# A change to a kernel

A Trainium2 kernel in raw Bass. Each change is traced through the code before it is run; then its result is given, and at the end why.

## The inputs

From the reference program:

~~~python
D_MODEL = 1024
BATCH = 1
SEQ = 512
DEPTH = 1
CHUNK = 64
Q_BLOCK = 128
N_MEM = 256
HEAD_DIM = 64
A_HEADS = 4
A_QK_DIM = HEAD_DIM
A_V_DIM = 2 * HEAD_DIM
B_HEADS = 8
B_DIM = HEAD_DIM
B_LEFT_CHUNKS = 8
B_BAND = B_LEFT_CHUNKS + 1
REL_CLIP = 128
C_HEADS = 4
C_DIM = 128
D_FF = 2816
ROPE_THETA = 10000.0
EPS = 1e-6
NEG = -1e30
N_BRANCH = 3
A_Q = A_HEADS * 2 * A_QK_DIM
A_V = A_HEADS * A_V_DIM
B_W = B_HEADS * B_DIM
C_W = C_HEADS * C_DIM
BRANCH_W = 512
IN_COLS = 2 * A_Q + A_V + 3 * B_W + C_W
_first_inputs = first_inputs
_narrow_inputs = first_inputs
MEM_LEN = 256
NSA_HEADS = 16
NSA_KV_GROUPS = 4
NSA_HPG = NSA_HEADS // NSA_KV_GROUPS
CMP_LEN = 32
CMP_STRIDE = 16
CMP_HIDDEN = 256
SEL_BLOCK = 64
SEL_TOPK = 8
WINDOW = 512
ROPE_THETA_2 = 500000.0
ROPE_DIM = HEAD_DIM // 4
RNN_WIDTH = D_MODEL
RNN_BLOCKS = 16
RNN_BLOCK_DIM = RNN_WIDTH // RNN_BLOCKS
CONV_WIDTH = 4
RGLRU_C = 8.0
XATTN_HEADS = 4
XATTN_WIDTH = XATTN_HEADS * HEAD_DIM
D_FF_2 = 4 * D_MODEL
def setup_inputs(seed=0):
    out = dict(first_inputs(seed))
    for name, value in second_inputs(seed + 1).items():
        if name != "x":
            out[name + "_2"] = value
    return out
def setup_inputs(seed=0):
    import zlib
    import numpy as np
    out = dict(_drawn_inputs(seed))
    spreads = {}
    factors = {'mem_2': 8.0,
     'g_mix_2': 8.0,
     'w_in_2': 8.0,
     'cmp_pos_k_2': 8.0,
     'cmp_pos_v_2': 64.0,
     'w_cmp_k1_2': 8.0,
     'w_cmp_k2_2': 8.0,
     'w_cmp_v1_2': 8.0,
     'w_cmp_v2_2': 8.0,
     'conv_w_2': 64.0,
     'conv_b_2': 64.0,
     'w_rg_a_2': 64.0,
     'b_rg_a_2': 64.0,
     'w_rg_i_2': 64.0,
     'b_rg_i_2': 64.0,
     'rg_lambda_2': 64.0,
     'g_mem_2': 8.0,
     'w_mem_kv_2': 8.0,
     'w_xo_2': 8.0,
     'w_o_2': 8.0,
     'g_mlp_2': 64.0,
     'g_final_2': 8.062,
     'w_up_2': 6.456,
     'w_down_2': 5.896}
    for name, (base, spread) in spreads.items():
        noise = np.random.default_rng([zlib.crc32(name.encode()), seed]).standard_normal(out[name].shape)
        drawn = base * np.exp(spread * noise) if base else spread * noise
        out[name] = __import__('jax').numpy.asarray(drawn.astype(out[name].dtype))
    for name, factor in factors.items():
        out[name] = (out[name] * factor).astype(out[name].dtype)
    return out
~~~

## The kernel

This version passes the check below. Parts that the changes do not touch are left out, as marked.

~~~python
import math
from contextlib import ExitStack
import numpy as np
import concourse.bass as bass
from concourse import mybir
F32 = mybir.dt.float32
F32R = mybir.dt.float32r
ACT = mybir.ActivationFunctionType
ALU = mybir.AluOpType
AX = mybir.AxisListType
P = 128
T = 512
TT = T // P
D = 1024
DC = D // P
# ... lines 16 to 26 left out
VEC_COLS = {}
# ... lines 28 to 34 left out
):
    VEC_COLS[_name] = (_at, _n)
    _at += _n
NVEC = _at
CST_COLS = {}
_at = 0
for _name, _n in (
    ("ident", 128), ("mask_chunk", 512), ("mask_causal", 512), ("mask_cmp", 128), ("valid", 4),
# ... lines 43 to 48 left out
def shape_constants():
# ... lines 50 to 52 left out
        at, n = CST_COLS[name]
        out[: a.shape[0], at:at + n] = a.reshape(a.shape[0], n)
    put("ident", np.eye(P, dtype=f))
# ... lines 56 to 81 left out
def build(nc, a, out, stop=None):
    ctx = ExitStack()
    with ctx:
        sem = lambda name: ctx.enter_context(nc.semaphore(name))
        top = [16512]
        peak = [0]
        def place(name, shape, dt=F32, at=None):
            size = 4
            for n in shape[1:]:
                size *= n
            off = top[0] if at is None else at
            t = nc.alloc_sbuf_tensor_at(name, shape, dt, offset=off)
            if at is None:
                top[0] += (size + 31) // 32 * 32
                peak[0] = max(peak[0], top[0])
                assert top[0] <= 229344, (name, top[0])
            return t
        xT_at = top[0]
        xT = place("xT", [P, DC, T])
# ... lines 101 to 106 left out
        vec = place("vec", [P, NVEC])
        ones = place("ones", [P, P])
# ... lines 109 to 113 left out
        st = place("st", [P, 96])
        nst = place("nst", [P, 3, TT, 8])
        eps = place("eps", [P, 1])
# ... lines 117 to 122 left out
        sqb = [place(f"sqb{s}", [P, T]) for s in range(2)]
        acc = place("acc", [P, T])
        htmp = [place(f"htmp{s}", [P, T]) for s in range(2)]
        diag = place("diag", [P, TT, P])
# ... lines 127 to 130 left out
        bias = place("bias", [P, T], at=S_at + 8192)
# ... lines 132 to 136 left out
        def V(name, c=0, n=1):
            at, _ = VEC_COLS[name]
            return vec[:, at + c:at + c + n]
        ident = C("ident")
        memx = [place(f"memx{m}", [P, MT, D]) for m in range(2)]
        mH = [place(f"mH{m}", [P, DC, MEM], F32R) for m in range(2)]
        mL = [place(f"mL{m}", [P, DC, MEM], F32R) for m in range(2)]
        tkM = place("tkM", [P, MT, 512])
        xin = place("xin", [P, TT, D], at=top[0])
        assert top[0] + 16384 <= 229344
        top[0] = arena
        gH = place("gH", [P, 16, T], F32R)
# ... lines 149 to 154 stand in the diff
        QZ = [place(f"QZ{s}", [P, T]) for s in range(4)]
        bias2 = [bias, place("bias1", [P, T])]
        bias_raw = place("bias_raw", [P, 2, T], at=arena + 8 * 2048)
        PT_at = top[0]
        PT = [place(f"PT{s}", [P, TT, T]) for s in range(2)]
# ... lines 160 to 214 left out
        ps = [ctx.enter_context(nc.psum_tensor(f"ps{b}", [P, T], F32)) for b in range(8)]
        cst_in, x_in, mem_in = sem("cst_in"), sem("x_in"), sem("mem_in")
        w_raw = [sem(f"w_raw{s}") for s in range(2)]
        w_hi = [sem(f"w_hi{s}") for s in range(2)]
        w_lo = [sem(f"w_lo{s}") for s in range(2)]
        slot0_used = sem("slot0_used")
        mm_full = [sem(f"mm_full{b}") for b in range(8)]
        mm_free = [sem(f"mm_free{b}") for b in range(8)]
        pool_cst = sem("pool_cst")
        dve_step, act_step = sem("dve_step"), sem("act_step")
        sq_ready, sq_used = sem("sq_ready"), sem("sq_used")
        stat_full, sd_ready, diag_ready, rr_full = sem("stat_full"), sem("sd_ready"), sem("diag_ready"), sem("rr_full")
        h_tmp, h_hi, h_lo = sem("h_tmp"), sem("h_hi"), sem("h_lo")
        g_hi, g_lo, g_prod = sem("g_hi"), sem("g_lo"), sem("g_prod")
        tok_sq, tok_red, tok_sd, tok_ready = sem("tok_sq"), sem("tok_red"), sem("tok_sd"), sem("tok_ready")
        turn_full, turn_free = sem("turn_full"), sem("turn_free")
        def rows(w):
            return w.rearrange("(c p) n -> p c n", p=P)
        def cols_of(w, base, step, n=256):
            return lambda i: rows(w)[:, :, bass.ds(i * step + base, n)]
# ... lines 235 to 244 left out
        def tok_stage(name, its, w, c0, step=512):
            src = [lambda i, h=h: rows(w)[:, 4 * h:4 * h + 4, bass.ds(i * step + c0, 512)] for h in range(2)]
# ... lines 247 to 250 left out
        def down_stage(name, its, w, r0, nk):
            src = [lambda i, s=s: rows(w)[:, r0:r0 + nk, bass.ds(i * 256 + 128 * s, 128)] for s in range(2)]
            stage(name, its, src, [(nk, 128)] * 2, (0, 2), [0, 2])
        def ffn_stages(n, wg, wu, wd):
            for half, (c0, its, nk) in enumerate(((0, 6, 12), (1536, 5, 10))):
# ... lines 256 to 262 left out
        for n, name in enumerate(("aq", "ak", "av", "bq", "bk", "bv", "cq")):
# ... lines 264 to 286 left out
        def loop(eng, n, body):
# ... lines 288 to 290 left out
            else:
                with eng.Fori(0, n) as i:
# ... lines 293 to 297 left out
        NORMS = ("ffn1", "mix", "ffn2", "final", "g_mix", "g_mlp", "g_final")
        NORM = {n: j for j, n in enumerate(NORMS)}
        HSET = {n: j for j, n in enumerate(("ffn1", "mix", "y1", "ffn2", "g_mix", "y2", "g_mlp"))}
        GAIN = {"ffn1": "ffn1_norm", "mix": "mix_norm", "ffn2": "ffn2_norm", "final": "final_norm",
                "g_mix": "g_mix", "g_mlp": "g_mlp", "g_final": "g_final"}
        G0, at = {}, 0
# ... lines 304 to 311 left out
        PREP_N = {n: j for j, n in enumerate(("mk", "aq", "ak", "bq", "bk", "cq"))}
        red0, at = {}, 0
# ... lines 314 to 317 left out
        sp_out, spilled, spill_back = sem("sp_out"), sem("spilled"), sem("spill_back")
        cmp_in, rg_in = sem("cmp_in"), sem("rg_in")
        bias_in = [sem(f"bias_in{h}") for h in range(2)]
        z_in = [sem(f"z_in{m}") for m in range(2)]
        xt_ready, x_turned, mem_norm_ready, mem_lo, mem_turned, mem_hi, mem_sd, mem_sq = (sem(x) for x in (
            "xt_ready", "x_turned", "mem_norm_ready", "mem_lo", "mem_turned", "mem_hi", "mem_sd", "mem_sq"))
        o_hi, o_lo, ox_hi, ox_lo, out_copied, out_turned = (sem(x) for x in ("o_hi", "o_lo", "ox_hi", "ox_lo", "out_copied", "out_turned"))
        cmp_rb, cmp_h, cmp_hid, cmp_o, cmp_copied, cmp_rope, cmp_turn = (sem(x) for x in (
            "cmp_rb", "cmp_h", "cmp_hid", "cmp_o", "cmp_copied", "cmp_rope", "cmp_turn"))
        xp_ready, xc_ready, rg_full, rg_sig, rg_u = (sem(x) for x in ("xp_ready", "xc_ready", "rg_full", "rg_sig", "rg_u"))
        lam_sum, lam_exp, y_done, y1_done, y2_done, merged = (sem(x) for x in ("lam_sum", "lam_exp", "y_done", "y1_done", "y2_done", "merged"))
        xp_zero, sp_in, sp_exp, sp_ready = (sem(x) for x in ("xp_zero", "sp_in", "sp_exp", "sp_ready"))
        rg_a, rg_t, rg_m2, rg_mult = (sem(x) for x in ("rg_a", "rg_t", "rg_m2", "rg_mult"))
        out_ready, acc_zero, qz_zero, vc_done, wrg_zero = (sem(x) for x in ("out_ready", "acc_zero", "qz_zero", "vc_done", "wrg_zero"))
        attn_at = {}
        atc = [0, 0, 0, 0]
        for n, its, steps, turns, maps, groups in (("A", 2, 16, 8, 2, 2), ("B", 4, 8, 8, 4, 1), ("C", 2, 8, 8, 2, 2),
                                                   ("N0", 2, 36, 36, 18, 2), ("N1", 2, 36, 36, 18, 2),
                                                   ("X", 2, 8, 8, 4, 1)):
            staged0 = attn_at[last]["stage0"] + attn_at[last]["its"] if attn_at else 0
            attn_at[n] = dict(its=its, n=steps, S0=atc[0], T0=atc[1], M0=atc[2], O0=atc[3], turns=turns, maps=maps, groups=groups, stage0=staged0)
            last = n
# ... lines 340 to 346 stand in the diff
        S_RING, T_RING, PV_RING, O_RING = 4, 2, 3, 2
        def load_tile(sp, S, i, s):
            nk, nc_ = S["shp"][s]
            dst = wraw[s][:, 0:nk * nc_].rearrange("p (c n) -> p c n", c=nk)
            sp.dma_start(dst, S["src"][s](i)).then_inc(w_raw[s], 16)
        block = ctx.enter_context(nc.Block())
        @block.sync
        def _(sp):
            sp.dma_start(cst[:, :], a["cst"]).then_inc(cst_in, 16)
            sp.dma_start(vec[:, :], a["vec"]).then_inc(cst_in, 16)
            for m, name in enumerate(("mem", "mem_2")):
# ... lines 358 to 372 left out
        def pool_squares(pool, j, first=False):
            pool.wait_ge(sq_ready, 8 * j + 1)
            pool.memset(acc[:, :], 0.0).then_inc(acc_zero, 1)
            pool.wait_ge(acc_zero, j + 1)
            with pool.Fori(0, DC // 2) as i:
                for s in range(2):
                    pool.wait_ge(sq_ready, i * 2 + (8 * j + s + 1))
                    pool.wait_ge(sq_used, i * 2 + (8 * j + s + 2))
                    pool.tensor_tensor(acc[:, :], acc[:, :], sqb[s][:, :], ALU.add).then_inc(sq_used, 1)
        @block.gpsimd
        def _(pool):
            pool.memset(ones[:, :], 1.0).then_inc(pool_cst, 1)
            pool.memset(eps[:, :], EPS).then_inc(pool_cst, 1)
            pool.memset(kcT[:, :, :], 0.0).then_inc(pool_cst, 1)
            pool.memset(vcp[:, :, :], 0.0).then_inc(pool_cst, 1)
            pool.memset(diag[:, 0, 0:2], 0.0).then_inc(sq_used, 2)
            pool_squares(pool, 0)
            if stop == "mk": return
            pool_squares(pool, 1)
            for z in range(4):
                half = slice(64, 128) if z % 2 == 0 else slice(0, 64)
                pool.wait_ge(sq_used, 2 + 16) if z == 0 else pool.wait_ge(qz_zero, z)
                pool.memset(QZ[z][half, :], 0.0).then_inc(qz_zero, 1)
            if stop in ("aq", "ak", "av", "bq"): return
            for h in range(8 + 2):
                if h >= 2:
# ... lines 399 to 403 left out
                    pool.wait_ge(bias_in[h % 2], 16 * (h // 2))
                    pool.tensor_tensor(b[:, :], bias_raw[:, h % 2, :], C("mask_chunk"), ALU.add).then_inc(bias_ready, 1)
                if h < 8:
                    if h >= 2:
                        pool.wait_ge(bias_ready, h - 1)
# ... lines 409 to 418 stand in the diff
                pool.dma_start(w2c[:, m, :, :], a[f"w_cmp_{n}2_2"][0].rearrange("(c p) n -> p c n", p=P)).then_inc(cmp_in, 16)
            for m in range(2):
                for g in range(4):
                    pool.wait_ge(mm_free[2 * m + g // 2], 1 + stages["kc"]["m0"][2 * m + g // 2] + 1)
                    src = kcv[64 * (g % 2):64 * (g % 2) + 64, 2 * m + g // 2, :]
# ... lines 424 to 429 left out
            for m, n in enumerate("ai"):
# ... lines 431 to 445 left out
            pool.dma_start(xT[:, :, :].rearrange("p c t -> p (c t)"), spill).then_inc(spill_back, 16)
            if stop == "wo2": return
            pool_squares(pool, NORM["g_mlp"])
            pool_squares(pool, NORM["g_final"])
        class Order:
            def __init__(self, eng, sem_):
                self.eng, self.sem, self.n, self.i, self.per = eng, sem_, 0, None, 0
            def __call__(self, ins):
                ins.then_inc(self.sem, 1)
                self.n += 1
                self.eng.wait_ge(self.sem, self.n if self.i is None else self.i * self.per + self.n)
            def loop(self, n, per, body):
# ... lines 458 to 462 left out
                else:
                    at = self.n
                    with self.eng.Fori(0, n) as i:
# ... lines 466 to 491 left out
        def step_of(kind, t):
            if kind == "A":
                return t // 8, t % 2, (t % 8) // 2
            if kind == "N":
                pair, x = t // 18, (t % 18) // 2
                return 2 * pair + t % 2, "c" if x == 0 else "s" if x < 5 else "w", (x - 1) % 4 if x else 0
# ... lines 498 to 592 left out
        def act_attention(act, name, o_to):
# ... lines 594 to 596 left out
            def body(i):
                for slot in range(A["n"] + lag - 1):
                    if slot < A["n"]:
# ... lines 600 to 605 left out
                        else:
# ... lines 607 to 609 left out
                            act.activation(S_of(kind, t)[:, 0:n], S_of(kind, t)[:, 0:n], ACT.Exp, bias=st[:, 8 + t % 4:9 + t % 4],
                                           scale=-1.0, accum_out=st[:, 12 + t % 4:13 + t % 4]).then_inc(s_exp, 1)
# ... lines 612 to 653 left out
        def dve_attention(dve, order, name, stage_in, mask_of, gate_of=None):
            kind = name[0]
            A = attn_at[name]
            def body(i):
                stage_in(i)
                for slot in range(A["n"] + 1):
                    if slot < A["n"]:
# ... lines 661 to 665 left out
                        if m == "c":
                            order(dve.tensor_tensor(s_[:, 0:n], ps[4 + t % 4][:, 0:n], C("mask_cmp"), ALU.add))
                            v = s_[:, 0:n].rearrange("p (q k) -> p q k", q=TT)
                            order(dve.tensor_reduce(st[:, 32:36], v, AX.X, ALU.max))
                            dve.tensor_tensor(v, v, st[:, 32:36].unsqueeze(2).broadcast_to([P, TT, NC32]), ALU.subtract).then_inc(s_masked, 1)
                        else:
                            if kind == "B" and qt == 0:
                                dve.wait_ge(bias_ready, i * 2 + (h + 1))
                            dve.sem_inc(s_taken, 1)
                            neg_max = st[:, 8 + t % 4:9 + t % 4]
                            scored = dve.tensor_tensor_reduce(s_[:, 0:n], ps[4 + t % 4][:, 0:n], mask_of(t, n), -1.0,
                                                              0.0 if m == "w" and qt < TT - 1 else 3e38, ALU.add, ALU.min, neg_max)
                            if m == "w" and qt == TT - 1:
                                order(scored)
                                order(dve.tensor_scalar(st[:, 52 + t % 4:53 + t % 4], neg_max, 0.0, None, ALU.min))
# ... lines 681 to 683 left out
                    if t >= 0:
# ... lines 685 to 689 left out
                        if m == "c":
                            v = s_[:, 0:n].rearrange("p (q k) -> p q k", q=TT)
                            order(dve.tensor_reduce(st[:, 36:40], v, AX.X, ALU.add))
                            order(dve.reciprocal(st[:, 40:44], st[:, 36:40]))
                            order(dve.tensor_tensor(st[:, 44:48], st[:, 40:44], gate_of(i, h, m, None), ALU.mult))
                            dve.tensor_tensor(v, v, st[:, 44:48].unsqueeze(2).broadcast_to([P, TT, NC32]), ALU.mult).then_inc(s_norm, 1)
                        else:
                            if m == "w":
                                order(dve.scalar_tensor_tensor(st[:, 12 + c:13 + c], st[:, 48 + c:49 + c], C("pads")[:, qt:qt + 1],
                                                               st[:, 12 + c:13 + c], ALU.mult, ALU.add))
                            order(dve.reciprocal(st[:, 16 + c:17 + c], st[:, 12 + c:13 + c]))
                            if kind == "A" and m == 1:
                                order(dve.tensor_tensor(st[:, 16 + c:17 + c], st[:, 16 + c:17 + c], gs[:, 3:4], ALU.mult))
                                dve.scalar_tensor_tensor(s_[:, 0:n], s_[:, 0:n], st[:, 16 + c:17 + c], S_of(kind, t - 1)[:, 0:n],
                                                         ALU.mult, ALU.add).then_inc(s_norm, 1)
                            elif kind == "N":
                                dve.tensor_scalar(s_[:, 0:n], s_[:, 0:n], st[:, 16 + c:17 + c], gate_of(i, h, m, qt),
                                                  ALU.mult, ALU.mult).then_inc(s_norm, 1)
                            else:
                                dve.tensor_scalar(s_[:, 0:n], s_[:, 0:n], st[:, 16 + c:17 + c], None, ALU.mult).then_inc(s_norm, 1)
# ... lines 710 to 720 left out
        def pe_cols(pe, S, banks, rh, rl, ready, n=T, fresh=False):
            def body(i, chunks_outside=False):
                for s in range(2):
# ... lines 724 to 729 left out
                    if chunks_outside and s == 0:
                        for b in banks[s]:
                            pe.wait_ge(mm_free[b], free_before(S, b, i))
                        for kc in range(nk):
                            ready(pe, s, kc)
                            for g, b in enumerate(banks[s]):
# ... lines 736 to 739 left out
                    for g, b in enumerate(banks[s]):
# ... lines 741 to 746 left out
            if fresh:
# ... lines 748 to 751 left out
                else:
                    with pe.Fori(1, S["its"]) as i:
# ... lines 754 to 756 left out
        def pe_toks(pe, S, i, lh, ll, ready, tiles=TT, fresh=False):
            for s in range(2):
                pe.wait_ge(w_lo[s], i + (S["k0"] + 1))
                outside = fresh and s == 0
                for n in range(4 * tiles):
# ... lines 762 to 767 left out
                    a_, b_ = lh[:, kc, t * P:(t + 1) * P], ll[:, kc, t * P:(t + 1) * P]
                    wh, wl = whi[s][:, k * 512:(k + 1) * 512], wlo[s][:, k * 512:(k + 1) * 512]
                    mm = mm3(pe, ps[t][:, :], a_, b_, wh, wl, kc == 0, kc == 7)
# ... lines 771 to 774 left out
        def pe_norm(pe, name):
            j = NORM[name]
            pe.wait_ge(sq_used, 2 + 8 * (j + 1))
            for q in range(TT):
                mm = pe.matmul(ps[4][:, q:q + 1], acc[:, q * P:(q + 1) * P], ones[:, 0:1], start=True, stop=True)
# ... lines 780 to 785 stand in the diff
                pe.wait_ge(mm_free[1], free_after(stages["m2"], 1, 0))
            elif name == "oa":
                pe.wait_ge(oa_ready, 4)
            else:
                pe.wait_ge(tok_ready, t0 + tiles)
            for c in range(nchunks):
                if c0 + c >= 4:
                    pe.wait_ge(turn_free, c0 + c - 3)
                for t in range(tiles):
                    mm = pe.transpose(ps[4 + (c0 + c) % 4][:, t * P:(t + 1) * P], cols(t, c), ident)
                mm.then_inc(turn_full, 1)
        def hset_ready(name):
            j = HSET[name]
            def ready(pe, s, kc):
                if s == 0 or kc >= 4:
                    pe.wait_ge(h_lo, 8 * j + kc + 1)
# ... lines 802 to 821 left out
        def pv_a(i, m, src, ob):
            for q in range(TT):
                for kc in range(q + 1):
                    mm = nc.tensor.matmul(ob[:, q * P:(q + 1) * P], src[:, kc, q * P:(q + 1) * P],
                                          Vt[:, kc, bass.ds((i * 2 + m) * P, P)], start=kc == 0, stop=kc == q)
# ... lines 827 to 852 left out
        def pe_compress(pe):
# ... lines 854 to 869 left out
            for aa in range(2):
                mm = pe.transpose(ps[6][:, 256 + aa * NC32:256 + aa * NC32 + NCMP],
                                  kct[:, 2 * aa:2 * aa + 2, :].rearrange("p g d -> p (g d)"), ident[0:NCMP, 0:NCMP])
# ... lines 873 to 882 left out
        def _(pe):
            pe.wait_ge(cst_in, 32)
            pe.wait_ge(x_in, 32)
            for c in range(DC):
                if c >= 2:
                    pe.wait_ge(xt_ready, c - 1)
                for t in range(TT):
                    mm = pe.transpose(ps[6 + c % 2][:, t * P:(t + 1) * P], xin[:, t, c * P:(c + 1) * P], ident)
                mm.then_inc(x_turned, 1)
            for m in range(2):
                pe.wait_ge(mem_norm_ready, m + 1)
                for c in range(0, DC, 2):
# ... lines 895 to 897 left out
                    for d in range(2):
                        for t in range(MT):
                            mm = pe.transpose(ps[n % 4][:, (2 * d + t) * P:(2 * d + t + 1) * P],
                                              memx[m][:, t, (c + d) * P:(c + d + 1) * P], ident)
# ... lines 902 to 914 left out
            pe_norm(pe, "ffn1")
            if stop == "up10": return
            pe_ffn(pe, 1, "ffn1")
            pe_norm(pe, "mix")
# ... lines 919 to 946 left out
                        pe_.wait_ge(o_lo, 4 * n + kc + 1)
                pe_cols(pe, stages[f"gate{n}"], QUAD,
                        lambda i, s, kc, n=n: hH[:, kc, :] if s == 0 else oH[n % 2][:, kc, :],
                        lambda i, s, kc, n=n: hL[:, kc, :] if s == 0 else oL[n % 2][:, kc, :], ready)
            pe_cols(pe, stages["wo"], QUAD, hh, hl, hset_ready("y1"), fresh=True)
# ... lines 952 to 959 stand in the diff
            pe_compress(pe)
            if stop == "xr": return
            pe_cols(pe, stages["xr"], QUAD, hh, hl, no_wait)
            pe_rg(pe)
# ... lines 964 to 989 left out
            for t in range(TT):
                mm = pe.transpose(ps[3][:, t * 48:(t + 1) * 48], ngT[:, t * P:(t + 1) * P], ident[0:48, 0:48])
# ... lines 992 to 1015 left out
            pe_norm(pe, "g_mlp")
# ... lines 1017 to 1019 left out
            pe_norm(pe, "g_final")
            for c in range(DC):
                pe.wait_ge(h_tmp, 8 * 6 + c + 1)
                if c >= 2:
                    pe.wait_ge(out_copied, c - 1)
                for t in range(TT):
                    mm = pe.transpose(ps[6 + c % 2][:, t * P:(t + 1) * P], htmp[c % 2][:, t * P:(t + 1) * P], ident)
                mm.then_inc(out_turned, 1)
        def act_norm_scale(act, name):
            j = NORM[name]
            act.wait_ge(stat_full, j + 1)
            act.activation(st[:, 0:4], ps[4][:, 0:4], ACT.Sqrt, bias=eps[:, 0:1], scale=1.0 / D).then_inc(sd_ready, 1)
        def act_hset(act, name, src_ready, src):
            j = HSET[name]
            for c in range(DC):
                src_ready(c)
                act.activation(hH[:, c, :], src(c), ACT.Copy).then_inc(h_hi, 1)
        def act_norm(act, name):
            act_norm_scale(act, name)
            j = NORM[name]
            act_hset(act, name, lambda c: act.wait_ge(h_tmp, 8 * j + c + 1), lambda c: htmp[c % 2][:, :])
        def act_sq(act, j, c, i=0):
            act.wait_ge(sq_used, i * 2 + (8 * j + c + 1))
            act.activation(sqb[c % 2][:, :], xT[:, i * 2 + c, :], ACT.Square).then_inc(sq_ready, 1)
        def act_ffn_up(act, n, half):
            S = stages[f"up{n}{half}"]
            g0 = G0[f"{n}{half}"]
            def body(i):
# ... lines 1048 to 1050 left out
                    act.activation(act_t[g][:, :], ps[g][:, :], ACT.Silu).then_inc(mm_free[g], 1)
                act_split(act, S, 0, i)
                for g in range(2):
                    act.wait_ge(mm_free[2 + g], free_after(S, 2 + g, i))
                    act.activation(gH[:, i * 2 + g, :], prod[g][:, :], ACT.Copy).then_inc(g_hi, 1)
# ... lines 1056 to 1067 stand in the diff
                body(S["its"] - 1)
            else:
                loop(act, S["its"], body)
        def act_quad(act, name, evac, after=None):
            S = stages[name]
# ... lines 1073 to 1081 left out
        def act_tok_norm(act, name, tiles, heads, tkb):
# ... lines 1083 to 1085 left out
            act.wait_ge(sq_used, 2 + 8 * (1 if name == "mk" else NORM["mix"] + 1))
            for t in range(tiles):
# ... lines 1088 to 1090 left out
                act.activation(sqb[t % 2][:, :], ps[t][:, :], ACT.Square).then_inc(tok_sq, 1)
# ... lines 1092 to 1094 left out
            for t in range(tiles):
                act.wait_ge(tok_red, r0 + t + 1)
                act.activation(nst[:, 1, t, 0:heads], nst[:, 0, t, 0:heads],
                               ACT.Sqrt, bias=eps[:, 0:1], scale=heads / 512.0).then_inc(tok_sd, 1)
            if name == "cq":
                act_split(act, S, 1, 0)
        def act_turned(act, name, n, dst, scale=1.0, w=T):
            _, c0 = PREP[name]
            for c in range(n):
                act.wait_ge(turn_full, c0 + c + 1)
                act.activation(dst(c), ps[4 + (c0 + c) % 4][:, 0:w], ACT.Copy, scale=scale).then_inc(turn_free, 1)
# ... lines 1106 to 1112 left out
        def _(act):
# ... lines 1114 to 1117 left out
            for m in range(2):
                for t in range(MT):
                    order(act.activation(prod_junk[:, 0:D], memx[m][:, t, :], ACT.Square, accum_out=st[:, 64 + 2 * m + t:65 + 2 * m + t]))
                act.activation(st[:, 68 + 2 * m:70 + 2 * m], st[:, 64 + 2 * m:66 + 2 * m], ACT.Sqrt, bias=eps[:, 0:1], scale=1.0 / D).then_inc(mem_sd, 1)
            for c in range(DC):
                act.wait_ge(xt_ready, c + 1)
                act_sq(act, 0, c)
# ... lines 1125 to 1127 left out
            for m in range(2):
                for c in range(DC):
                    n = 4 * m + c // 2
                    act.wait_ge(mem_turned, n + 1)
                    act.activation(mH[m][:, c, :], ps[n % 4][:, (c % 2) * MEM:(c % 2 + 1) * MEM], ACT.Copy,
                                   scale=V("mem_norm" if m == 0 else "g_mem", c)).then_inc(mem_hi, 1)
# ... lines 1134 to 1138 left out
            act_turned(act, "mk", 4, lambda c: mkT[:, c, :], V("c_k"), MEM)
# ... lines 1140 to 1147 left out
            act_norm(act, "ffn1")
            if stop == "up10": return
            for half in range(2):
                act_ffn_up(act, 1, half)
                act_down(act, f"dn1{half}", NORM["mix"] if half else None)
            act.wait_ge(lam_sum, 1)
            act.activation(lamw[:, 2:4], lamw[:, 0:2], ACT.Exp).then_inc(lam_exp, 1)
            act_norm(act, "mix")
            if stop == "aq": return
            for n, name in enumerate(("aq", "ak")):
# ... lines 1158 to 1167 left out
            act.activation(oas[:, 1, :, :], oas[:, 0, :, :], ACT.Sqrt, bias=eps[:, 0:1], scale=1.0 / P).then_inc(oa_sd, 1)
            for n, name in enumerate(("bq", "bk")):
# ... lines 1170 to 1177 left out
            act_turned(act, "bk", 4, lambda c: KT[:, c, :], V("b_k"))
# ... lines 1179 to 1193 left out
            for n in range(3):
                S = stages[f"gate{n}"]
                def body(i, S=S, n=n):
                    for g in range(2):
                        act.wait_ge(mm_full[g], full(S, g, i))
                        act.wait_ge(mm_free[2 + g], free_before(S, 2 + g, i))
                        act.activation(sg[g][:, :], ps[g][:, :], ACT.Sigmoid,
                                       bias=vec[:, bass.ds(i * 2 + (VEC_COLS["b_gate"][0] + 8 * n + g), 1)]).then_inc(mm_free[g], 1)
# ... lines 1202 to 1206 left out
            j = HSET["y1"]
            def y_ready(c):
                act.wait_ge(y_done, c + 1)
            act_hset(act, "y1", y_ready, lambda c: y[:, c, :])
            def resid_evac(name, j):
                S = stages[name]
                def evac(i, b):
                    act.wait_ge(mm_free[b], free_after(S, b, i))
                    act.wait_ge(sq_used, 8 * j + 4 * i + b + 1)
                    act.activation(sqb[b % 2][:, :], xT[:, 4 * i + b, :], ACT.Square).then_inc(sq_ready, 1)
                return evac
            act_quad(act, "wo", resid_evac("wo", NORM["ffn2"]))
            if stop == "up20": return
            act_norm(act, "ffn2")
            for half in range(2):
# ... lines 1222 to 1231 stand in the diff
            act_quad(act, "gr", lambda i, b: act.activation(gg[:, 4 * i + b, :], ps[b][:, :], ACT.Gelu_apprx_tanh).then_inc(mm_free[b], 1))
            for m in range(2):
                for hc in range(2):
                    act.wait_ge(cmp_h, 2 * m + hc + 1)
# ... lines 1236 to 1254 left out
            act.activation(sp8[:, 1, :], sp8[:, 0, :], ACT.Exp, scale=-1.0).then_inc(sp_exp, 1)
            for c in range(DC):
                for m, (t, n) in enumerate(((rg, "b_rg_a"), (gi, "b_rg_i"))):
                    act.wait_ge(rg_full, 2 * c + m + 1)
                    act.activation(t[:, c, :], ps[4 + 2 * (c % 2) + m][:, :], ACT.Sigmoid, bias=V(n, c)).then_inc(rg_sig, 1)
            act.wait_ge(sp_ready, 1)
            act.wait_ge(rg_sig, 16)
            for c in range(DC):
                act.activation(av[:, c, :], rg[:, c, :], ACT.Exp, scale=sp8[:, 6, c:c + 1]).then_inc(rg_a, 1)
                act.wait_ge(rg_a, c + 1)
                act.activation(rg[:, c, :], rg[:, c, :], ACT.Tanh, scale=sp8[:, 7, c:c + 1]).then_inc(rg_t, 1)
# ... lines 1266 to 1273 left out
            for c in range(DC):
                act.wait_ge(rg_m2, c + 1)
                act.activation(rg[:, c, :], rg[:, c, :], ACT.Sqrt).then_inc(rg_mult, 1)
# ... lines 1277 to 1284 left out
            for n, name in enumerate(("ksv", "kwv")):
# ... lines 1286 to 1295 left out
            for g in range(2):
                act.wait_ge(mm_full[g], full(S, g, 0))
                act.activation(qx[:, g, :], ps[g][:, :], ACT.Copy, scale=0.125).then_inc(mm_free[g], 1)
# ... lines 1299 to 1321 left out
            act_hset(act, "y2", lambda c: act.wait_ge(y2_done, c + 1), lambda c: yacc[:, c, :])
            if stop == "wo2": return
            act.wait_ge(spill_back, 16)
            act_quad(act, "wo2", resid_evac("wo2", NORM["g_mlp"]))
            act_norm(act, "g_mlp")
            for half in range(2):
# ... lines 1328 to 1343 left out
                act_down(act, f"md{half}", NORM["g_final"] if half else None)
# ... lines 1345 to 1348 left out
        def dve_norm_scale(dve, order, name):
            j = NORM[name]
            dve.wait_ge(sd_ready, j + 1)
            order(dve.reciprocal(st[:, 4:8], st[:, 0:4]))
            dve.tensor_tensor(diag[:, :, :], ident.unsqueeze(1).broadcast_to([P, TT, P]),
                              st[:, 4:8].unsqueeze(2).broadcast_to([P, TT, P]), ALU.mult).then_inc(diag_ready, 1)
            dve.wait_ge(rr_full, j + 1)
        def dve_lo(dve, j, c, src):
            dve.wait_ge(h_hi, 8 * j + c + 1)
# ... lines 1358 to 1363 stand in the diff
                    if c >= 2:
                        dve.wait_ge(h_lo, 8 * j + c - 1)
                    dve.scalar_tensor_tensor(htmp[c % 2][:, :], xT[:, c, :], V(GAIN[name], c), ps[5][:, :],
                                             ALU.mult, ALU.mult).then_inc(h_tmp, 1)
                if c:
                    dve_lo(dve, j, c - 1, htmp[(c - 1) % 2][:, :])
# ... lines 1370 to 1383 left out
        def dve_down(dve, key, scale):
            S = stages[key]
            def body(i):
                for s in range(2):
                    dve.wait_ge(mm_full[2 * s], full(S, 2 * s, i))
                    x_ = xT[:, i * 2 + s, :]
                    dve.scalar_tensor_tensor(x_, ps[2 * s][:, :], scale, x_, ALU.mult, ALU.add).then_inc(mm_free[2 * s], 1)
# ... lines 1391 to 1405 left out
        def dve_tok_norm(dve, order, name, tiles, heads, tkb, rope=None):
# ... lines 1407 to 1410 left out
            for t in range(tiles):
                dve.wait_ge(tok_sq, r0 + t + 1)
                dve.tensor_reduce(nst[:, 0, t, 0:heads], sqb[t % 2][:, :].rearrange("p (h d) -> p h d", h=heads), AX.X, ALU.add).then_inc(tok_red, 1)
            if name != "cq":
                dve_split(dve, S, 1, 0)
            for t in range(tiles):
                dve.wait_ge(tok_sd, r0 + t + 1)
                order(dve.reciprocal(nst[:, 2, t, 0:heads], nst[:, 1, t, 0:heads]))
                dve.wait_ge(mm_free[t], free_after(S, t, 0))
                v = tkb[:, t, :].rearrange("p (h d) -> p h d", h=heads)
                r = nst[:, 2, t, 0:heads].unsqueeze(2).broadcast_to([P, heads, d])
                if rope is None:
                    dve.tensor_tensor(v, v, r, ALU.mult).then_inc(tok_ready, 1)
                else:
                    order(dve.tensor_tensor(v, v, r, ALU.mult))
                    c_ = rtab[:, rope, t, :].unsqueeze(1).broadcast_to([P, heads, HD])
                    s_ = rtab[:, rope + 1, t, :].unsqueeze(1).broadcast_to([P, heads, HD])
# ... lines 1428 to 1432 left out
                    dve.tensor_tensor(v, t1, t2, ALU.add).then_inc(tok_ready, 1)
            if name == "cq":
                dve_split(dve, S, 1, 0)
        def dve_tok_rope(dve, order, name, stage_name, i):
            S = stages[stage_name]
            for t in range(TT):
# ... lines 1439 to 1441 left out
                c_ = C("cosN")[:, 8 * t:8 * t + 8].unsqueeze(1).broadcast_to([P, 8, 8])
                s_ = C("sinN")[:, 8 * t:8 * t + 8].unsqueeze(1).broadcast_to([P, 8, 8])
                for n, (x_, f_) in enumerate(((x1, c_), (x2, s_), (x2, c_), (x1, s_))):
# ... lines 1445 to 1447 left out
                dve.tensor_tensor(x2, rn[2][:, :, :], rn[3][:, :, :], ALU.add).then_inc(tok_ready, 1)
# ... lines 1449 to 1452 left out
        def _(dve):
            order = Order(dve, dve_step)
            for b in range(8):
                dve.memset(st[:, 80 + b:81 + b], 0.0).then_inc(mm_free[b], 1)
            dve.memset(st[:, 88:89], 0.0).then_inc(t_free, T_RING)
            dve.memset(st[:, 89:90], 0.0).then_inc(pv_done, PV_RING)
            dve.memset(st[:, 90:91], 0.0).then_inc(o_free, O_RING)
            dve.memset(st[:, 91:92], 0.0).then_inc(g_prod, 2)
            dve.wait_ge(cst_in, 32)
# ... lines 1462 to 1467 stand in the diff
            dve.tensor_reduce(lamw[:, 1:2], V("lam", 128, 64), AX.X, ALU.add).then_inc(lam_sum, 1)
            for m in range(2):
                dve.wait_ge(mem_sd, m + 1)
                order(dve.reciprocal(st[:, 72 + 2 * m:74 + 2 * m], st[:, 68 + 2 * m:70 + 2 * m]))
                for t in range(MT):
                    ins = dve.tensor_scalar(memx[m][:, t, :], memx[m][:, t, :], st[:, 72 + 2 * m + t:73 + 2 * m + t], None, ALU.mult)
                ins.then_inc(mem_norm_ready, 1)
            for c in range(DC):
                dve.wait_ge(x_turned, c + 1)
                dve.tensor_copy(xT[:, c, :], ps[6 + c % 2][:, :]).then_inc(xt_ready, 1)
# ... lines 1478 to 1480 left out
            for m in range(2):
                for c in range(DC):
                    n = 4 * m + c // 2
                    dve.wait_ge(mem_hi, 2 * n + 2)
                    dve.scalar_tensor_tensor(mL[m][:, c, :], ps[n % 4][:, (c % 2) * MEM:(c % 2 + 1) * MEM],
                                             V("mem_norm" if m == 0 else "g_mem", c), f32(mH[m][:, c, :]),
# ... lines 1487 to 1493 left out
            dve_norm(dve, order, "ffn1")
# ... lines 1495 to 1500 left out
            dve.tensor_scalar(gs[:, 3:4], lamw[:, 4:5], -LAMBDA_INIT, None, ALU.add)
            dve_norm(dve, order, "mix")
            if stop == "aq": return
            cos_, sin_ = (C(n).rearrange("p (q d) -> p q d", q=TT) for n in ("cosA", "sinA"))
            for r, (n, scale) in enumerate((("a_qg", HD ** -0.5), ("a_kg", 1.0))):
                g_ = lambda a_, b_: V(n, a_, b_).unsqueeze(1).broadcast_to([P, TT, b_])
                if scale != 1.0:
                    order(dve.tensor_scalar(V(n, 0, 64), V(n, 0, 64), scale, None, ALU.mult))
# ... lines 1509 to 1511 left out
            for r, name in enumerate(("aq", "ak")):
# ... lines 1513 to 1532 left out
            order(dve.reciprocal(oas[:, 2, :, :], oas[:, 1, :, :]))
            dve.wait_ge(o_free, O_RING + attn_at["B"]["O0"])
            for h in range(4):
                v = oT[:, h, :].rearrange("p (q d) -> p q d", q=TT)
                dve.tensor_tensor(v, v, oas[:, 2, h, :].unsqueeze(2).broadcast_to([P, TT, P]), ALU.mult).then_inc(oa_ready, 1)
# ... lines 1538 to 1543 left out
            def stage_b(i):
# ... lines 1545 to 1548 left out
                dve.tensor_copy(vst[:, :, :], Vt[:, :, bass.ds(i * P, P)]).then_inc(staged, 1)
# ... lines 1550 to 1553 left out
            def stage_c(i):
                dve.wait_ge(pv_done, M_(attn_at["C"], i, 0) + PV_RING)
                for h in range(2):
                    dve.tensor_copy(QZ[h][:, :], QT[:, i * 2 + h, :])
                    ins = dve.tensor_copy(vst[:, 2 * h:2 * h + 2, :], mv[:, :, bass.ds((i * 2 + h) * P, P)])
# ... lines 1559 to 1567 left out
            for n in range(3):
                S = stages[f"gate{n}"]
                def body(i, S=S, n=n):
                    dve_split(dve, S, 0, i)
                    for g in range(2):
# ... lines 1573 to 1577 left out
                        if n:
                            dve.wait_ge(mm_free[2 + g], free_after(S, 2 + g, i))
                            ins = dve.tensor_tensor(yc, yc, gt[g][:, :], ALU.add)
# ... lines 1581 to 1586 left out
            for c in range(DC):
                dve_lo(dve, HSET["y1"], c, y[:, c, :])
            def resid(name):
                S = stages[name]
                def work(i, b):
                    dve.wait_ge(mm_full[b], full(S, b, i))
                    x_ = xT[:, 4 * i + b, :]
                    dve.tensor_tensor(x_, ps[b][:, :], x_, ALU.add).then_inc(mm_free[b], 1)
                return work
            dve_quad(dve, "wo", resid("wo"))
            if stop == "up20": return
            dve_norm(dve, order, "ffn2")
# ... lines 1599 to 1608 stand in the diff
            def blocks(m):
                dve.wait_ge(z_in[m], 16 * 8)
                for k in range(16):
                    if m and not k:
                        dve.wait_ge(cmp_h, 2)
                    dve.tensor_scalar(RB[:, k, :, :], Z[m][:, :, 2 * k:2 * k + 16 * (NCMP - 1) + 1:16],
                                      V("pos_k" if m == 0 else "pos_v", k), None, ALU.add).then_inc(cmp_rb, 1)
# ... lines 1616 to 1619 left out
            c_ = C("cosC")[0:NCMP, :].unsqueeze(1).broadcast_to([NCMP, 4, 8])
            s_ = C("sinC")[0:NCMP, :].unsqueeze(1).broadcast_to([NCMP, 4, 8])
            r_ = [crn[:, n, :, :] for n in range(4)]
            for n, (x_, f_) in enumerate(((x1, c_), (x2, s_), (x2, c_), (x1, s_))):
# ... lines 1624 to 1626 left out
            dve.tensor_tensor(x2, r_[2], r_[3], ALU.add).then_inc(cmp_rope, 1)
# ... lines 1628 to 1632 left out
            order(dve.tensor_scalar(L(5), V("rg_lambda", 0, 8), -1.0, None, ALU.mult))
            dve.tensor_tensor(L(0), L(5), V("rg_lambda", 0, 8), ALU.max).then_inc(sp_in, 1)
            def conv(i, b):
                c = 4 * i + b
                dve.wait_ge(mm_free[b], free_after(stages["xr"], b, i))
                w = lambda k: V("conv_w", 8 * k + c)
                order(dve.tensor_scalar(xc[:, c, :], xp[c % 2][:, 0:T], w(0), V("conv_b", c), ALU.mult, ALU.add))
                for k in range(1, 4):
                    ins = dve.scalar_tensor_tensor(xc[:, c, :], xp[c % 2][:, k:T + k], w(k), xc[:, c, :], ALU.mult, ALU.add)
# ... lines 1642 to 1646 left out
            order(dve.tensor_scalar(L(2), L(1), 2.0, None, ALU.add))
            order(dve.reciprocal(L(3), L(2)))
            order(dve.tensor_tensor(L(2), L(1), L(3), ALU.mult))
            order(dve.tensor_tensor(L(3), L(2), L(2), ALU.mult))
            order(dve.tensor_scalar(L(4), L(3), 1.0 / 17, 1.0 / 15, ALU.mult, ALU.add))
            for k in (13, 11, 9, 7, 5, 3, 1):
                order(dve.tensor_tensor(L(4), L(4), L(3), ALU.mult))
                order(dve.tensor_scalar(L(4), L(4), 1.0 / k, None, ALU.add))
# ... lines 1655 to 1657 left out
            order(dve.tensor_tensor(L(4), L(4), L(5), ALU.add))
# ... lines 1659 to 1663 left out
            for c in range(DC):
                dve.wait_ge(rg_t, c + 1)
                order(dve.tensor_tensor(rt2[c % 2][:, :], av[:, c, :], av[:, c, :], ALU.mult))
                dve.scalar_tensor_tensor(rg[:, c, :], rt2[c % 2][:, :], 1.0, rg[:, c, :], ALU.add, ALU.mult).then_inc(rg_m2, 1)
# ... lines 1668 to 1673 left out
            for c in range(DC):
                dve.wait_ge(rg_mult, c + 1)
                order(dve.tensor_tensor(gi[:, c, :], gi[:, c, :], rg[:, c, :], ALU.mult))
                order(dve.tensor_tensor_scan(rg[:, c, :], av[:, c, :], gi[:, c, :], 0.0, ALU.mult, ALU.add))
# ... lines 1678 to 1688 left out
            order(dve.tensor_tensor(ng[:, :, 0:48:3], ng[:, :, 0:48:3], C("valid").unsqueeze(2).broadcast_to([P, TT, 16]), ALU.mult))
# ... lines 1690 to 1712 left out
            def merge(S, used, src, last):
                def work(i, b):
# ... lines 1715 to 1718 left out
                    ins = dve.tensor_tensor(yacc[:, c, :], yacc[:, c, :], src[:, c, :], ALU.add)
# ... lines 1720 to 1753 left out
            for c in range(DC):
                if c >= 2:
                    dve.wait_ge(out_turned, c - 1)
                dve.scalar_tensor_tensor(htmp[c % 2][:, :], xT[:, c, :], V("g_final", c), ps[5][:, :], ALU.mult, ALU.mult).then_inc(h_tmp, 1)
# ... lines 1758 to 1760 left out
def lay_out(inputs):
    arrays = {n: np.ascontiguousarray(inputs[n]) for n in _INS}
    vec = np.zeros((P, NVEC), np.float32)
    def put(name, a):
        at, n = VEC_COLS[name]
# ... lines 1766 to 1783 left out
    at = np.clip(np.arange(P)[:, None] + T - P - np.arange(T)[None, :], -P, P) + P
# ... lines 1785 to 1798 left out
~~~

## The check

Each version is built for the chip and then run in the instruction-level simulator with its race detector on. The run must end, and the outputs must be finite and agree with the reference within bounds. A version can fail by a data race, a semaphore race, a deadlock, NaN or inf, wrong values, a read of memory that it has not written, or a refusal by the build. The simulator fills memory that was never written with NaN and refuses most reads of bytes that still belong to an earlier tile. The race detector takes semaphore waits and drains, with what follows from them, as order. Queue order serves between TensorE's matmuls and transposes, except in the row-tile case below; on another engine it does not order a compute instruction's write after an earlier compute instruction's read, whatever the distance. It also counts as data races, when nothing orders them, two engines on one PSUM bank and 32-partition quadrant, reads included; two matmuls from different row tiles of one tiling mode into one bank and quadrant; and two Pool instructions in which different Q7 cores both read or both write the same 16 partitions, the cores being counted from each operand's start partition. A wait on an engine's compute instruction covers its earlier compute instructions. Most reads of SBUF or PSUM bytes last written under another tensor's name are refused, padding included.

## Change 1, to the kernel above

~~~diff
--- before.py
+++ after.py
@@ -149,6 +149,7 @@
         gL = place("gL", [P, 16, T], F32R)
         act_t = [place(f"act_t{s}", [P, T]) for s in range(2)]
         prod = [place(f"prod{s}", [P, T]) for s in range(2)]
+        acc_g = place("acc_g", [P, T])
         prod_junk = place("junk", [P, D], at=norm_at + 4096 + 2048)
         top[0] = arena
         oT = place("oT", [P, 12, T])
@@ -340,7 +341,7 @@
             atc = [atc[0] + its * steps, atc[1] + its * turns, atc[2] + its * maps, atc[3] + its * groups]
         s_full, s_taken, s_masked, s_exp, s_norm = (sem(x) for x in ("s_full", "s_taken", "s_masked", "s_exp", "s_norm"))
         t_full, t_free, pv_done, o_free, staged = (sem(x) for x in ("t_full", "t_free", "pv_done", "o_free", "staged"))
-        bias_ready = sem("bias_ready")
+        bias_ready, pair_ready = sem("bias_ready"), sem("pair_ready")
         oa_sq, oa_sd, oa_ready = (sem(x) for x in ("oa_sq", "oa_sd", "oa_ready"))
         for n, per in (("A", 24), ("B", 8), ("C", 8), ("N0", 76), ("N1", 76), ("X", 8)):
             attn_at[n]["order"] = per
@@ -409,10 +410,17 @@
                     pool.dma_start(bias_raw[:, h % 2, :], a["rel"][h]).then_inc(bias_in[h % 2], 16)
             if stop in ("gate0", "wo"): return
             pool_squares(pool, NORM["ffn2"])
-            pool_squares(pool, NORM["final"])
-            pool_squares(pool, NORM["g_mix"])
+            pool.wait_ge(sq_ready, 8 * NORM["final"] + 1)
+            for m, a_ in enumerate((acc, acc_g)):
+                pool.memset(a_[:, :], 0.0).then_inc(acc_zero, 1)
+                pool.wait_ge(acc_zero, NORM["final"] + 1 + m)
+            with pool.Fori(0, DC) as i:
+                for s, a_ in enumerate((acc, acc_g)):
+                    pool.wait_ge(sq_ready, i * 2 + (8 * NORM["final"] + s + 1))
+                    pool.wait_ge(sq_used, i * 2 + (8 * NORM["final"] + s + 2))
+                    pool.tensor_tensor(a_[:, :], a_[:, :], sqb[s][:, :], ALU.add).then_inc(sq_used, 1)
             if stop == "kc": return
-            pool.wait_ge(h_lo, 8 * (HSET["g_mix"] + 1))
+            pool.wait_ge(h_tmp, 8 * (NORM["g_mix"] + 1))
             pool.dma_start(spill, xT[:, :, :].rearrange("p c t -> p (c t)")).then_inc(spilled, 16)
             for m, n in enumerate("kv"):
                 pool.dma_start(w1c[m][:, :, :], a[f"w_cmp_{n}1_2"][0].rearrange("(m p) n -> p m n", p=P)).then_inc(cmp_in, 16)
@@ -780,6 +788,16 @@
             mm.then_inc(stat_full, 1)
             pe.wait_ge(diag_ready, j + 1)
             pe.matmul(ps[5][:, :], ones[:, :], diag[:, :, :].rearrange("p a b -> p (a b)"), start=True, stop=True).then_inc(rr_full, 1)
+        def pe_norm_pair(pe):
+            j = NORM["g_mix"]
+            pe.wait_ge(sq_used, 2 + 8 * (j + 1))
+            for m, a_ in enumerate((acc, acc_g)):
+                for q in range(TT):
+                    mm = pe.matmul(ps[4][:, 4 * m + q:4 * m + q + 1], a_[:, q * P:(q + 1) * P], ones[:, 0:1], start=True, stop=True)
+                mm.then_inc(stat_full, 1)
+            for m in range(2):
+                pe.wait_ge(diag_ready, j + m)
+                pe.matmul(ps[5 + m][:, :], ones[:, :], diag[:, :, :].rearrange("p a b -> p (a b)"), start=True, stop=True).then_inc(rr_full, 1)
         def pe_turn(pe, name, cols, nchunks, tiles=TT, src=None):
             t0, c0 = PREP[name]
             if name == "m2":
@@ -952,8 +970,7 @@
             if stop == "up20": return
             pe_norm(pe, "ffn2")
             pe_ffn(pe, 2, "ffn2")
-            pe_norm(pe, "final")
-            pe_norm(pe, "g_mix")
+            pe_norm_pair(pe)
             if stop == "kc": return
             pe_cols(pe, stages["kc"], QUAD, hh, hl, hset_ready("g_mix"), fresh=True)
             pe_cols(pe, stages["gr"], QUAD, hh, hl, no_wait)
@@ -1056,12 +1073,19 @@
                 act_split(act, S, 1, i)
             loop(act, S["its"], body)
         def act_down(act, key, j=None):
+            pair = j == NORM["final"]
             S = stages[key]
             def body(i):
                 for s in range(2):
                     if j is not None:
                         act.wait_ge(mm_free[2 * s], free_after(S, 2 * s, i))
-                        act_sq(act, j, s, i)
+                        if pair:
+                            for m in range(2):
+                                act.wait_ge(sq_used, i * 4 + (8 * j + 2 * s + m + 1))
+                                gain = {"scale": vec[:, bass.ds(i * 2 + (VEC_COLS["final_norm"][0] + s), 1)]} if m else {}
+                                act.activation(sqb[m][:, :], xT[:, i * 2 + s, :], ACT.Square, **gain).then_inc(sq_ready, 1)
+                        else:
+                            act_sq(act, j, s, i)
                     act_split(act, S, s, i)
             if S["name"] == LAST:
                 loop(act, S["its"] - 1, body)
@@ -1222,10 +1246,10 @@
                 act_ffn_up(act, 2, half)
                 act_down(act, f"dn2{half}", NORM["final"] if half else None)
             act_norm_scale(act, "final")
-            for c in range(DC):
-                act.wait_ge(h_tmp, 8 * NORM["final"] + c + 1)
-                act_sq(act, NORM["g_mix"], c)
-            act_norm(act, "g_mix")
+            act.wait_ge(stat_full, NORM["g_mix"] + 1)
+            act.wait_ge(pair_ready, 1)
+            act.activation(st[:, 56:60], st[:, 60:64], ACT.Sqrt, bias=eps[:, 0:1], scale=1.0 / D).then_inc(sd_ready, 1)
+            act_hset(act, "g_mix", lambda c: act.wait_ge(h_tmp, 8 * NORM["final"] + c + 1), lambda c: htmp[c % 2][:, :])
             if stop == "kc": return
             act_quad(act, "kc", lambda i, b: act.activation(kcv[:, b, :], ps[b][:, :], ACT.Copy).then_inc(mm_free[b], 1))
             act.wait_ge(spilled, 16)
@@ -1358,6 +1382,8 @@
             dve.tensor_tensor(hL[:, c, :], src, f32(hH[:, c, :]), ALU.subtract).then_inc(h_lo, 1)
         def dve_norm(dve, order, name):
             dve_norm_scale(dve, order, name)
+            dve_norm_chunks(dve, name)
+        def dve_norm_chunks(dve, name):
             j = HSET[name]
             for c in range(DC + 1):
                 if c < DC:
@@ -1462,6 +1488,7 @@
             dve.tensor_scalar(gs[:, 0:1], V("a_sub"), 1.0 - LAMBDA_INIT, None, ALU.mult)
             dve.tensor_scalar(gs[:, 1:2], V("b_q"), HD ** -0.5, None, ALU.mult)
             dve.tensor_scalar(gs[:, 2:3], V("c_q"), P ** -0.5, None, ALU.mult)
+            dve.tensor_tensor(V("g_mix", 0, 8), V("g_mix", 0, 8), V("final_norm", 0, 8), ALU.mult)
             order(dve.tensor_tensor(V("lam", 0, 64), V("lam", 0, 64), V("lam", 64, 64), ALU.mult))
             order(dve.tensor_tensor(V("lam", 128, 64), V("lam", 128, 64), V("lam", 192, 64), ALU.mult))
             dve.tensor_reduce(lamw[:, 0:1], V("lam", 0, 64), AX.X, ALU.add)
@@ -1599,10 +1626,25 @@
             for half in range(2):
                 dve_ffn_up(dve, 2, half)
                 dve_down(dve, f"dn2{half}", 0.5)
-            dve_norm_scale(dve, order, "final")
+            j = NORM["final"]
+            dve.wait_ge(sd_ready, j + 1)
+            order(dve.reciprocal(st[:, 4:8], st[:, 0:4]))
+            dve.wait_ge(stat_full, j + 2)
+            order(dve.tensor_tensor(st[:, 60:64], ps[4][:, 4:8], st[:, 4:8], ALU.mult))
+            dve.tensor_tensor(st[:, 60:64], st[:, 60:64], st[:, 4:8], ALU.mult).then_inc(pair_ready, 1)
+            dve.wait_ge(sd_ready, j + 2)
+            order(dve.reciprocal(st[:, 76:80], st[:, 56:60]))
+            order(dve.tensor_tensor(st[:, 76:80], st[:, 76:80], st[:, 4:8], ALU.mult))
+            for m, at in enumerate((76, 4)):
+                if m:
+                    dve.wait_ge(rr_full, j + 1)
+                dve.tensor_tensor(diag[:, :, :], ident.unsqueeze(1).broadcast_to([P, TT, P]),
+                                  st[:, at:at + 4].unsqueeze(2).broadcast_to([P, TT, P]), ALU.mult).then_inc(diag_ready, 1)
+            dve_norm_chunks(dve, "g_mix")
+            dve.wait_ge(rr_full, j + 2)
+            dve.wait_ge(h_lo, 8 * (HSET["g_mix"] + 1))
             for c in range(DC):
-                dve.scalar_tensor_tensor(xT[:, c, :], xT[:, c, :], V("final_norm", c), ps[5][:, :], ALU.mult, ALU.mult).then_inc(h_tmp, 1)
-            dve_norm(dve, order, "g_mix")
+                dve.scalar_tensor_tensor(xT[:, c, :], xT[:, c, :], V("final_norm", c), ps[6][:, :], ALU.mult, ALU.mult).then_inc(h_tmp, 1)
             if stop == "kc": return
             for s in range(2):
                 dve_split(dve, stages["kc"], s, 0)
~~~

### Trace

1. The diff, hunk by hunk.
- SBUF: `acc_g` [P, T] is added after `prod`.
- Semaphores: `pair_ready` is added.
- Pool: the `final` and `g_mix` square sums become one loop of 8 trips, with 16 adds into `acc` and `acc_g`. The spill waits on `h_tmp` instead of `h_lo`.
- PE: `pe_norm_pair` is added, with ps[4] columns 0:8, ps[5], ps[6], `stat_full`, `diag_ready` and `rr_full`. It replaces two `pe_norm` calls.
- ACT: `act_down` issues two squares per chunk when `j` is `final`, and a second Sqrt goes st[60:64] to st[56:60]. `act_hset` for g_mix waits on `h_tmp` 24+c+1.
- DVE: `dve_norm` is split, `g_mix` is premultiplied by `final_norm`, and a combined scale sequence is followed by a late xT rescale from ps[6].

2. Does the algebra hold? Let r1 = 1/sqrt(mean(x²)+eps). The second sum is of (x·g_f)², because `gain` puts `final_norm` in the activation's scale. st[60:64] = sum·r1·r1, and its Sqrt with scale 1/D and its reciprocal give r2. st[76:80] = r2·r1. The chunk product is x·(g_mix·g_f)·r1·r2, the old value, and xT becomes x·g_f·r1. The values agree.

3. Square counts. NORM["final"] is 3, so the base is 24. ACT for i=0, s=0, m=0 waits `sq_used` 25, and the next square waits 26. At i=1 the first wait is 29; at i=3, s=1, m=1 it is 12+24+2+1+1 = 40. With the initial 2, `sq_used` 25 means 23 reads done, hence index 22, the last reader of that slot. Pool at i=0 waits `sq_ready` 25 and `sq_used` 26; at i=4, 33 and 34; at i=7, s=1, 40 and 41. Each `sq_used` wait also covers the previous Pool add. PE waits 2+8·5 = 42, which is all 40 reads. Both accumulators are then complete.

4. `acc_zero`. The earlier `ffn2` call ends at 3. The two memsets wait for 4 and 5, and the later `pool_squares(g_mlp)` waits 6 after one more increment. The count stays aligned.

5. `acc_g` bytes. Pool memsets it whole under its own name before the adds and PE reads it afterwards. From the arena start it lies past gH, gL, act_t and prod, at 73728 to 75776. The other arena tensors at that address are mostly left out. The memset waits on `sq_ready` 25, which comes after ffn2's up stages, and later arena writes follow the `stat_full` and `h_tmp` chain. No printed line contradicts this.

6. PE statistics, the first half. Entering, `stat_full` is 3 (ffn1, mix, ffn2). PE runs `for m, a_ in enumerate((acc, acc_g))`. For m=0 it writes ps[4][:, 0:4] and the fourth matmul brings `stat_full` to 4. For m=1 it goes on to `ps[4][:, 4 * m + q:4 * m + q + 1]`, columns 4 to 7, with no wait between the groups.

7. Who uses bank 4 meanwhile? ACT calls `act_norm_scale(act, "final")`, which does `act.wait_ge(stat_full, j + 1)`, with j=3: a wait for 4. It is met by the last matmul of m=0. ACT then runs `act.activation(st[:, 0:4], ps[4][:, 0:4], ACT.Sqrt, ...)`. Is this read ordered against the four m=1 matmuls? The stricter `act.wait_ge(stat_full, NORM["g_mix"] + 1)`, for 5, stands after this activation. PE's next wait, `diag_ready` 4, stands after the m=1 matmuls. So neither side orders the other.

8. Does the column split help? ps[4] is a 2 KiB bank, and the matmuls write 128 output partitions (a 128-column slice of `a_` is stationary), so all four quadrants are shared with the ACT read. The Trainium skill's PSUM page says two engines on the same bank and quadrant collide even at disjoint columns, and asks for guarding by bank and quadrant. The check counts this as a data race. In the removed version the next ps[4] write belonged to `pe_norm(pe, "g_mix")`, behind `sq_used` 42; those squares followed ACT's Sqrt, which closed the access. That link is gone, since all squares now come before the statistics.

9. The DVE read of ps[4][:, 4:8] waits `sd_ready` 4 (ACT's read finished) and `stat_full` 5 (PE's writes finished). That read is ordered against both.

10. Deadlock check. ACT's second Sqrt needs `pair_ready` 1, which DVE raises from `sd_ready` 4 and `stat_full` 5. DVE then needs `sd_ready` 5, raised by that Sqrt. `diag_ready` goes to 4 and PE writes ps[5], giving `rr_full` 4. DVE waits for that before overwriting `diag`, then raises `diag_ready` to 5, and PE writes ps[6]. There is no cycle.

11. Chunks. `h_tmp` goes 24 to 32 for the g_mix chunks, matching ACT's waits 25 to 32, and then 32 to 40 for the rescale, matching the spill's wait for 40. Before rewriting xT, DVE waits `rr_full` 5 and `h_lo` 40; the latter covers its own earlier reads of xT. ACT's square reads precede `sd_ready` 4, so they are ordered as well.

12. Small slots. Columns 56:60, 60:64 and 76:80 of `st` do not meet the printed ones, the nearest being 52:56, 64:76 and 80:92. V("g_mix") is rewritten after `cst_in` 32 and read by DVE only after many `order` waits. The dynamic scale column has the form that the b_gate bias uses.

13. Weighing. The arithmetic, the counts and the handshakes hold. The ACT Sqrt read of ps[4][:, 0:4], released at `stat_full` 4, is unordered with PE's writes of ps[4][:, 4:8]. It needs no rare schedule: the wait is satisfied exactly when the second group begins. The forecast is a data race on PSUM bank 4, met before any wrong value could be compared.

Verdict before the run: it fails with a data race (chance of passing: 4 in 100).

### Result

The version failed with a data race.

~~~text
PsumBankConflict: PSUM bank conflict (core 0): Activation READ(ps4) and the earlier PE WRITE(ps4) both use PSUM bank 4, partitions 0-31, and nothing orders them: the earlier instruction is PE instruction #5595 and engine Activation is only synchronized with PE instructions through #5591.
Prior Instruction I-4087 :  PE Matmult out=[dt.float32@ps4_set+7:[[512, 128], [1, 1]]] in=[dt.float32@ones_60_set:[[128, 128], [1, 1]], dt.float32@acc_g_101_set+384:[[512, 128], [1, 128]]] start_tensor_calc=True stop_tensor_calc=True tile_size=(128, 128) tile_position=(0, 0)  update:S[stat_full]++1
Current Instruction I-9817 : ACT Activation wait:S[stat_full]>=4 out=[dt.float32@st_65_set:[[96, 128], [1, 4]]] in=[dt.float32@ps4_set:[[512, 128], [1, 4]], dt.float32@eps_67_set:[[1, 128], [1, 1]], 0.0009765625, 0] func=ActivationFunctionType.Sqrt  update:S[sd_ready]++1
~~~

## Trying a fix

Steps 6 to 8 found this. PE #5595, `ps4_set+7` from `acc_g`, is the last matmul of the second group; Activation, waiting for `stat_full` 4, is synchronized only through #5591. The repair must place the wait for `stat_full` 5 before the first Sqrt, keeping the paired statistics and their columns.

~~~diff
--- before.py
+++ after.py
@@ -1246,6 +1246,6 @@
                 act_ffn_up(act, 2, half)
                 act_down(act, f"dn2{half}", NORM["final"] if half else None)
+            act.wait_ge(stat_full, NORM["g_mix"] + 1)
             act_norm_scale(act, "final")
-            act.wait_ge(stat_full, NORM["g_mix"] + 1)
             act.wait_ge(pair_ready, 1)
             act.activation(st[:, 56:60], st[:, 60:64], ACT.Sqrt, bias=eps[:, 0:1], scale=1.0 / D).then_inc(sd_ready, 1)
~~~

PE reaches `stat_full` 5 without waiting for ACT, so the earlier wait cannot deadlock. It covers all eight statistics matmuls before the first Sqrt reads bank 4, and DVE still reads after `sd_ready` 4. No count or address changes. What remains is a second fault hidden by the first, likely in left-out users of the `acc_g` bytes or of ps[6]; the printed order makes that unlikely. Chance of passing: 87 in 100.

The patched version passed the check.

The run confirms that no other fault was hidden, under the check; the patched version was not run on a chip. The patch cures the fault and gives up the overlap of the first Sqrt with the `acc_g` matmuls. A PE wait for `sd_ready` 4 between the two groups would also order them, so the "must" above is too strong: the moved wait is one repair, not the only one. "without waiting for ACT" is false: PE waits for `sq_used` 42, which needs ACT's squares, but they precede the moved wait.

## Why change 1 failed

The deciding rule is in the check and in the Trainium skill's PSUM page: two engines must be ordered per bank and quadrant, even at disjoint columns. In the passing kernel the second `pe_norm` waited on squares that ACT issued after its Sqrt.

A chip would be exposed too. The skill gives `PSUM_COLLISION`, status 1004 and mostly wrong read data when the accesses overlap.

The trace in hindsight. The cause was right as well, and steps 6 to 8 decided it. Recounted: `sq_used` waits 25, 29, 40 and 42; `acc_zero` 4, 5 and 6; `h_tmp` 25 to 32, then 33 to 40; `acc_g` at 73728 to 75776 past the arena start.

Step 5 rested partly on left-out arena lines. The patched version keeps `acc_g`, the loop counts, the handshake and the xT rescale, and it passes, which settles those doubts of steps 2 to 5 and 10 to 12 for the check. Step 9's ordering still serves the DVE read of `ps[4][:, 4:8]`.

To carry over. When two serial reductions are merged so that their matmuls run back to back, check whether the first result's reader is released while later matmuls still write the same PSUM bank and quadrant, whatever columns they use. List which wait in the removed code kept that reader ahead of the next write.
